# Moving the first weight-block sums of each FFN pair (X1 and X4) from the vector engine to the GpSimd queue

A Trainium2 kernel in raw Bass, reviewed for correctness before it was run.

## The reference

~~~python
import math
import jax, jax.numpy as jnp
from jax import lax
import numpy as np
D_MODEL = 1024
BATCH = 1
SEQ = 512
DEPTH = 2
DEC_BATCH = 8
DEC_SEQ = 8
PAST_LEN = 1024
PAGE_SIZE = 128
N_A = DEPTH // 2
N_B = DEPTH - N_A
D_RNN = D_MODEL
LRU_BW = 256
LRU_BLOCKS = D_RNN // LRU_BW
CONV_W = 4
LRU_C = 8.0
HEAD_DIM = 64
N_HEADS = D_MODEL // HEAD_DIM
N_KV = max(1, N_HEADS // 8)
GROUP = N_HEADS // N_KV
WINDOW = 128
D_FF = ((8 * D_MODEL // 3 + 127) // 128) * 128
EPS = 1e-6
NEG = -1e30
kernel_name = 'yoco_hawk_swa_sink_alibi_decoder'
def rms_norm(x, g):
    xf = x.astype(jnp.float32)
    y = xf * lax.rsqrt(jnp.mean(xf * xf, axis=-1, keepdims=True) + EPS)
    return (y * g.astype(jnp.float32)).astype(x.dtype)
def swiglu(x, w_gu, w_down):
    gu = x @ w_gu
    return (jax.nn.silu(gu[..., :D_FF]) * gu[..., D_FF:]) @ w_down
def alibi_slopes():
    return jnp.exp2(-8.0 * jnp.arange(1, N_HEADS + 1, dtype=jnp.float32) / N_HEADS)
def causal_conv(x, prefix, w, b):
    xe = jnp.concatenate([prefix.astype(x.dtype), x], axis=1)
    t = x.shape[1]
    y = b + sum(xe[:, k:k + t] * w[k] for k in range(CONV_W))
    return y, xe[:, xe.shape[1] - (CONV_W - 1):]
def block_diag(x, w, b):
    xb = x.reshape(x.shape[:-1] + (LRU_BLOCKS, LRU_BW))
    y = jnp.einsum('btnc,ncd->btnd', xb, w.astype(jnp.float32))
    return y.reshape(x.shape) + b.astype(jnp.float32)
def rg_lru(x, h0, w_a, b_a, w_x, b_x, lam):
    xf = x.astype(jnp.float32)
    r = jax.nn.sigmoid(block_diag(xf, w_a, b_a))
    i = jax.nn.sigmoid(block_diag(xf, w_x, b_x))
    log_a = -LRU_C * r * jax.nn.softplus(-lam.astype(jnp.float32))
    a = jnp.exp(log_a)
    u = jnp.sqrt(-jnp.expm1(2.0 * log_a)) * (i * xf)
    u = u.at[:, 0].add(a[:, 0] * h0.astype(jnp.float32))
    def combine(left, right):
        al, bl = left
        ar, br = right
        return al * ar, ar * bl + br
    _, h = lax.associative_scan(combine, (a, u), axis=1)
    return h, h[:, -1]
def recurrent_block(x, h0, buf0, w_in, conv_w, conv_b, w_a, b_a, w_x, b_x, lam, w_out):
    proj = x @ w_in
    gate, xr = proj[..., :D_RNN], proj[..., D_RNN:]
    xc, buf = causal_conv(xr, buf0, conv_w, conv_b)
    h, h_last = rg_lru(xc, h0, w_a, b_a, w_x, b_x, lam)
    y = (h.astype(x.dtype) * jax.nn.gelu(gate)) @ w_out
    return y, h_last.astype(x.dtype), buf
def window_attention(q, k, v, q_pos, k_pos, sinks):
    b, n, tq = q.shape[:3]
    qg = q.reshape(b, n, tq, N_KV, GROUP, HEAD_DIM)
    s = jnp.einsum('bnqkgd,bnskd->bnkgqs', qg, k).astype(jnp.float32) * (HEAD_DIM ** -0.5)
    diff = q_pos[:, :, None] - k_pos[:, None, :]
    valid = (diff >= 0) & (diff < WINDOW) & (k_pos[:, None, :] >= 0)
    slopes = alibi_slopes().reshape(N_KV, GROUP)
    bias = -slopes[None, :, :, None, None] * diff.astype(jnp.float32)[:, None, None]
    s = jnp.where(valid[:, None, None], s + bias, NEG)
    sink = sinks.astype(jnp.float32).reshape(N_KV, GROUP)[:, :, None, None]
    m = jnp.maximum(jnp.max(s, axis=-1, keepdims=True), sink)
    p = jnp.exp(s - m)
    p = p / (jnp.sum(p, axis=-1, keepdims=True) + jnp.exp(sink - m))
    o = jnp.einsum('bnkgqs,bnskd->bnqkgd', p.astype(v.dtype), v)
    return o.reshape(b, n, tq, N_HEADS * HEAD_DIM)
def prompt_window_attention(q, k, v, sinks):
    b, t = q.shape[:2]
    nb = t // WINDOW
    qb = q.reshape(b, nb, WINDOW, N_HEADS, HEAD_DIM)
    def band(z):
        zb = z.reshape(b, nb, WINDOW, N_KV, HEAD_DIM)
        prev = jnp.concatenate([jnp.zeros_like(zb[:, :1]), zb[:, :-1]], axis=1)
        return jnp.concatenate([prev, zb], axis=2)
    start = jnp.arange(nb, dtype=jnp.int32)[:, None] * WINDOW
    q_pos = start + jnp.arange(WINDOW, dtype=jnp.int32)[None]
    k_pos = start - WINDOW + jnp.arange(2 * WINDOW, dtype=jnp.int32)[None]
    o = window_attention(qb, band(k), band(v), q_pos, k_pos, sinks)
    return o.reshape(b, t, N_HEADS * HEAD_DIM)
def sample_window_attention(q, k_all, v_all, sinks):
    b, tq = q.shape[:2]
    tk = k_all.shape[1]
    q_pos = PAST_LEN + jnp.arange(tq, dtype=jnp.int32)
    k_pos = PAST_LEN + tq - tk + jnp.arange(tk, dtype=jnp.int32)
    o = window_attention(q.reshape(b, 1, tq, N_HEADS, HEAD_DIM), k_all[:, None], v_all[:, None],
                         q_pos[None], k_pos[None], sinks)
    return o.reshape(b, tq, N_HEADS * HEAD_DIM)
def trunk(x, rg_h0, rg_buf0, cache_k, cache_v, p):
    rg_h, rg_buf = [], []
    k_att = v_att = new_k = new_v = None
    for l in range(DEPTH):
        x = x + 0.5 * swiglu(rms_norm(x, p['ffn1_norm'][l]), p['ffn1_w_gu'][l], p['ffn1_w_down'][l])
        hn = rms_norm(x, p['mix_norm'][l])
        if l < N_A:
            y, hl, bl = recurrent_block(hn, rg_h0[l], rg_buf0[l], p['rg_w_in'][l], p['rg_conv_w'][l],
                                        p['rg_conv_b'][l], p['rg_w_a'][l], p['rg_b_a'][l], p['rg_w_x'][l],
                                        p['rg_b_x'][l], p['rg_lambda'][l], p['rg_w_out'][l])
            rg_h.append(hl)
            rg_buf.append(bl)
        else:
            j = l - N_A
            q = hn @ p['attn_w_q'][j]
            if cache_k is None:
                o = prompt_window_attention(q, k_att, v_att, p['attn_sinks'][j])
            else:
                o = sample_window_attention(q, k_att, v_att, p['attn_sinks'][j])
            y = o @ p['attn_w_o'][j]
        x = x + y
        x = x + 0.5 * swiglu(rms_norm(x, p['ffn2_norm'][l]), p['ffn2_w_gu'][l], p['ffn2_w_down'][l])
        if l == N_A - 1:
            b, t = x.shape[:2]
            kv = rms_norm(x, p['kv_norm']) @ p['w_kv']
            k = kv[..., :N_KV * HEAD_DIM].reshape(b, t, N_KV, HEAD_DIM)
            v = kv[..., N_KV * HEAD_DIM:].reshape(b, t, N_KV, HEAD_DIM)
            if cache_k is None:
                wb = min(WINDOW, t)
                k_att, v_att = k, v
            else:
                wb = cache_k.shape[1]
                k_att = jnp.concatenate([cache_k.astype(k.dtype), k], axis=1)
                v_att = jnp.concatenate([cache_v.astype(v.dtype), v], axis=1)
            new_k = k_att[:, k_att.shape[1] - wb:]
            new_v = v_att[:, v_att.shape[1] - wb:]
    y = rms_norm(x, p['final_norm'])
    return y, jnp.stack(rg_h), jnp.stack(rg_buf), new_k, new_v
def setup_inputs(seed: int = 0) -> dict:
    key = jax.random.key(seed)
    ks = iter(jax.random.split(key, 40))
    f32 = jnp.float32
    def nrm(shape, scale):
        return jax.random.normal(next(ks), shape, f32) * scale
    win_buf = min(WINDOW, PAST_LEN)
    a0 = jax.random.uniform(next(ks), (N_A, D_RNN), f32, 0.9, 0.999)
    s0 = a0 ** (1.0 / LRU_C)
    lam = jnp.log(s0) - jnp.log1p(-s0)
    return {
        'x_prompt': nrm((BATCH, SEQ, D_MODEL), 1.0),
        'x_sample': nrm((DEC_BATCH, DEC_SEQ, D_MODEL), 1.0),
        'state_rg_h': nrm((N_A, DEC_BATCH, D_RNN), 0.5),
        'state_rg_conv': nrm((N_A, DEC_BATCH, CONV_W - 1, D_RNN), 1.0),
        'cache_k': nrm((DEC_BATCH, win_buf, N_KV, HEAD_DIM), 1.0),
        'cache_v': nrm((DEC_BATCH, win_buf, N_KV, HEAD_DIM), 1.0),
        'ffn1_norm': 1.0 + nrm((DEPTH, D_MODEL), 0.01),
        'ffn1_w_gu': nrm((DEPTH, D_MODEL, 2 * D_FF), D_MODEL ** -0.5),
        'ffn1_w_down': nrm((DEPTH, D_FF, D_MODEL), D_FF ** -0.5),
        'mix_norm': 1.0 + nrm((DEPTH, D_MODEL), 0.01),
        'ffn2_norm': 1.0 + nrm((DEPTH, D_MODEL), 0.01),
        'ffn2_w_gu': nrm((DEPTH, D_MODEL, 2 * D_FF), D_MODEL ** -0.5),
        'ffn2_w_down': nrm((DEPTH, D_FF, D_MODEL), D_FF ** -0.5),
        'rg_w_in': nrm((N_A, D_MODEL, 2 * D_RNN), D_MODEL ** -0.5),
        'rg_conv_w': nrm((N_A, CONV_W, D_RNN), CONV_W ** -0.5),
        'rg_conv_b': nrm((N_A, D_RNN), 0.01),
        'rg_w_a': nrm((N_A, LRU_BLOCKS, LRU_BW, LRU_BW), LRU_BW ** -0.5),
        'rg_b_a': nrm((N_A, D_RNN), 0.01),
        'rg_w_x': nrm((N_A, LRU_BLOCKS, LRU_BW, LRU_BW), LRU_BW ** -0.5),
        'rg_b_x': nrm((N_A, D_RNN), 0.01),
        'rg_lambda': lam,
        'rg_w_out': nrm((N_A, D_RNN, D_MODEL), D_RNN ** -0.5),
        'kv_norm': 1.0 + nrm((D_MODEL,), 0.01),
        'w_kv': nrm((D_MODEL, 2 * N_KV * HEAD_DIM), D_MODEL ** -0.5),
        'attn_w_q': nrm((N_B, D_MODEL, N_HEADS * HEAD_DIM), D_MODEL ** -0.5),
        'attn_sinks': nrm((N_B, N_HEADS), 1.0),
        'attn_w_o': nrm((N_B, N_HEADS * HEAD_DIM, D_MODEL), (N_HEADS * HEAD_DIM) ** -0.5),
        'final_norm': 1.0 + nrm((D_MODEL,), 0.01),
    }
def reference(x_prompt, x_sample, state_rg_h, state_rg_conv, cache_k, cache_v,
              ffn1_norm, ffn1_w_gu, ffn1_w_down, mix_norm, ffn2_norm, ffn2_w_gu, ffn2_w_down,
              rg_w_in, rg_conv_w, rg_conv_b, rg_w_a, rg_b_a, rg_w_x, rg_b_x, rg_lambda, rg_w_out,
              kv_norm, w_kv, attn_w_q, attn_sinks, attn_w_o, final_norm):
    p = dict(ffn1_norm=ffn1_norm, ffn1_w_gu=ffn1_w_gu, ffn1_w_down=ffn1_w_down, mix_norm=mix_norm,
             ffn2_norm=ffn2_norm, ffn2_w_gu=ffn2_w_gu, ffn2_w_down=ffn2_w_down,
             rg_w_in=rg_w_in, rg_conv_w=rg_conv_w, rg_conv_b=rg_conv_b, rg_w_a=rg_w_a, rg_b_a=rg_b_a,
             rg_w_x=rg_w_x, rg_b_x=rg_b_x, rg_lambda=rg_lambda, rg_w_out=rg_w_out,
             kv_norm=kv_norm, w_kv=w_kv, attn_w_q=attn_w_q, attn_sinks=attn_sinks, attn_w_o=attn_w_o,
             final_norm=final_norm)
    b = x_prompt.shape[0]
    h0 = jnp.zeros((N_A, b, D_RNN), x_prompt.dtype)
    buf0 = jnp.zeros((N_A, b, CONV_W - 1, D_RNN), x_prompt.dtype)
    y_prompt, p_h, p_conv, p_k, p_v = trunk(x_prompt, h0, buf0, None, None, p)
    y_sample, s_h, s_conv, s_k, s_v = trunk(x_sample, state_rg_h, state_rg_conv, cache_k, cache_v, p)
    return (y_prompt, y_sample, p_h, p_conv, p_k, p_v, s_h, s_conv, s_k, s_v)
_drawn_inputs = setup_inputs
def setup_inputs(seed=0):
    import zlib
    import numpy as np
    out = dict(_drawn_inputs(seed))
    spreads = {}
    factors = {'ffn1_norm': 8.0,
     'mix_norm': 16.37,
     'ffn2_norm': 27.992,
     'rg_b_a': 40.622,
     'rg_b_x': 35.471,
     'kv_norm': 127.086,
     'final_norm': 200.0,
     'rg_conv_b': 4.651,
     'attn_sinks': 64.0}
    for name, (base, spread) in spreads.items():
        noise = np.random.default_rng([zlib.crc32(name.encode()), seed]).standard_normal(out[name].shape)
        drawn = base * np.exp(spread * noise) if base else spread * noise
        out[name] = __import__('jax').numpy.asarray(drawn.astype(out[name].dtype))
    for name, factor in factors.items():
        out[name] = (out[name] * factor).astype(out[name].dtype)
    return out
~~~

## The kernel before

This version passed the check below.

Parts that the change does not touch are left out, as marked.

~~~python
from contextlib import ExitStack
import concourse.bass as bass
from concourse import mybir
F32 = mybir.dt.float32
F32R = mybir.dt.float32r
ALU = mybir.AluOpType
ACT = mybir.ActivationFunctionType
AX_X = mybir.AxisListType.X
P = 128
D_MODEL, SEQ, DEC_BATCH, DEC_SEQ = 1024, 512, 8, 8
NS = DEC_BATCH * DEC_SEQ
NT = SEQ + NS
HT = NT // 2
KD = D_MODEL // P
FT = 22
HF = FT // 2
CONV_W = 4
HEAD_DIM, N_HEADS, N_KV = 64, 16, 2
WINDOW = 128
NBLK = SEQ // WINDOW
NKEY = WINDOW + NS
EPS = 1e-6
PRE = CONV_W - 1
SEG = PRE + DEC_SEQ
NE = PRE + SEQ + DEC_BATCH * SEG
NP = NE - PRE
S0 = SEQ + PRE
NSTATE = 1 + PRE + DEC_BATCH * (1 + PRE)
(V_F1A, V_F1B, V_MA, V_MB, V_F2A, V_F2B, V_KV, V_FIN,
 V_CW, V_CB, V_BA, V_BX, V_LAM, N_VEC) = (0, 1, 2, 3, 4, 5, 6, 7, 8, 12, 13, 14, 15, 16)
N_PAIR = KD // 2
X_BLOCKS = 7
# ... lines 33 to 35 left out
BW = 4 * P
CHUNKS = ((0, 8), (8, 16), (16, 22))
NORD = (0, 4, 1, 5, 2, 6, 3, 7)
PORDER = ((0, 1, 2, 3), (0, 1, 2, 3), (3, 0, 1, 2), (0, 1, 2, 3))
STD_BLOCK = (0, 2, 5, 7)
# ... lines 41 to 77 left out
def build(nc, A):
    base, KT, ACT_JOBS, RUNS = plan()
    NJ = len(KT)
# ... lines 81 to 90 left out
    with ExitStack() as ctx:
        def sb(name, shape, dt=F32):
            return ctx.enter_context(nc.sbuf_tensor(name, shape, dt))
        def sem(name):
            return ctx.enter_context(nc.semaphore(name))
        XW = N_PAIR * X_BLOCKS * HT
        x = sb("x", [P, KD, NT])
        SHARED = (("xs_hi", XW), ("xs_lo", XW), ("act_hi", KD * NT), ("act_lo", KD * NT), ("gw", 2 * 7 * BW))
        with ExitStack() as plain:
            xs_hi_f, xs_lo_f, act_hi_f, act_lo_f, gw_f = (
                plain.enter_context(nc.sbuf_tensor(name + "_f", [P, n], F32)) for name, n in SHARED)
        xs_hi, xs_lo, act_hi, act_lo, gw = (sb(name, [P, n], F32R) for name, n in SHARED)
        raw = sb("raw", [P, 10 * BW])
        g_hi = gw[:, 0:7 * BW]
        g_lo = gw[:, 7 * BW:14 * BW]
        w_hi = sb("w_hi", [P, 2, D_MODEL], F32R)
        w_lo = sb("w_lo", [P, 2, D_MODEL], F32R)
# ... lines 108 to 116 left out
        TW = 8 * HT
        temp = sb("temp", [P, TW])
        KW = 1792
        keep = sb("keep", [P, KW])
        ps = ctx.enter_context(nc.psum_tensor("ps", [P, 8, 512], F32))
# ... lines 122 to 133 left out
        X_TEMPS = ([x_temp, act_temp[2], act_temp[3], x_temp], [x_temp] * 4,
# ... lines 135 to 143 left out
        XT = KD * NT
        take = region(temp, TW)
        xe = take(2 * NE).rearrange("p (a n) -> p a n", a=2)
        tmp0 = take(NP)
        take = region(gw_f[:, :], 14 * BW)
        xc = take(4 * NP).rearrange("p (a n) -> p a n", a=4)
        rr = take(2 * NP).rearrange("p (a n) -> p a n", a=2)
# ... lines 151 to 167 left out
        alibi = ssum[:, 0:512].rearrange("p (a n) -> p a n", a=2)
        take = region(gw_f[:, :], 14 * BW)
        q_p = take(KD * SEQ).rearrange("p (m n) -> p m n", m=KD)
        prob = [take(4 * 256), take(4 * 256)]
# ... lines 172 to 190 left out
        raw_landed = [sem(f"raw_landed{i}") for i in range(4)]
        pair_landed = [sem(f"pair_landed{i}") for i in range(2)]
        stored = sem("stored")
        side_stored = sem("side_stored")
# ... lines 195 to 218 left out
        x43_lo_made = sem("x43_lo_made")
        x14_made = sem("x14_made")
        x2_made = sem("x2_made")
        x3_made = sem("x3_made")
# ... lines 223 to 286 left out
        FFN_GAIN = [V_F1A, V_F2A, V_F1B, V_F2B]
        MIX_GAIN = [V_MA, V_KV, V_MB]
        FFN_STAT = [0, 2, None, 5]
        Y_DVE = 5
        Y_STORES = ((0, 2), (2, Y_DVE), (Y_DVE, KD))
        Y_ORDER = (0, 5, 1, 2, 6, 3, 4, 7)
# ... lines 293 to 306 left out
        def gv(s, first, n=1, step=1):
            v = s.rearrange("p (b n) -> p b n", n=BW)
            return v[:, first:first + (n - 1) * step + 1:step, :]
        def pair_raw(g, first, n=1, step=1):
            return gv(raw, 5 * (g % 2) + first, n, step)
        R_X1, R_A21, R_A22, R_A11, R_A12 = range(5)
        def std_raw(j):
            at = BW * STD_BLOCK[slot_of[j]]
            return raw[:, at:at + KT[j] * P]
        def xb(s, p, first, n=1):
# ... lines 317 to 326 left out
        EVEN = ((0, HT), (HT, HT))
        BLOCKS = ((0, 256), (256, 320))
        PADDED = ((0, NP // 2), (NP // 2, NP // 2))
# ... lines 330 to 342 left out
        def pairs_of(f, c):
            u0, u1 = CHUNKS[c]
            return FT * f + u0, FT * f + u1, base["dn", f, c]
        block = ctx.enter_context(nc.Block())
        @block.sync
        def _(sp):
            def load_pair(g):
                f, u = divmod(g, FT)
                gate_row, up_row = (A["w_gu"][2 * FT * f + 2 * u + i] for i in range(2))
                for row, at in ((gate_row, R_A11), (up_row, R_A21)):
                    sp.dma_start(pair_raw(g, at, 2), row.rearrange("p (b n) -> p b n", b=2)).then_inc(
                        pair_landed[g % 2], 16)
            def pair(g, g0, c0):
                if g - g0 >= 2:
# ... lines 357 to 743 left out
        def _(act):
# ... lines 745 to 752 left out
            def hi_a(g):
                act.wait_ge(pair_landed[g % 2], 32 * (g // 2 + 1))
                if g:
                    act.wait_ge(p2_done, g)
                nc.scalar.activation(gv(g_hi, A11, 2), pair_raw(g, R_A11, 2), ACT.Copy).then_inc(a_hi_made, 1)
            def hi_a22(g):
                if g:
                    act.wait_ge(p4_done, g)
                nc.scalar.activation(gv(g_hi, A22), pair_raw(g, R_A22), ACT.Copy).then_inc(a22_hi_made, 1)
            def hi_x12(g):
                act.wait_ge(x2_made, g + 1)
                if g:
                    act.wait_ge(p6_done, g)
                nc.scalar.activation(gv(g_hi, X1, 2), pair_raw(g, R_X1, 2, 3), ACT.Copy).then_inc(x12_hi_made, 1)
            def hi_x43(g):
                act.wait_ge(x3_made, g + 1)
                if g:
                    act.wait_ge(p7_done, g)
                nc.scalar.activation(gv(g_hi, X4, 2), pair_raw(g, R_A21, 2, 3), ACT.Copy).then_inc(x43_hi_made, 1)
            def snap_v2(g):
                act.wait_ge(p7_done, g + 1)
# ... lines 774 to 865 left out
            def mixer_out(j0, f, stat):
                for m in range(KD):
                    prep_next(j0 + m)
                    if m == 5:
                        hi_a(FT * f)
                    if m == 6:
                        hi_x12(FT * f)
                    i = m // 2
                    act.wait_ge(dve_evac, evac(j0 + m))
# ... lines 875 to 1007 left out
            def key_value():
                j, f, g = base["kv"], 2, FT * 2
                hi_a(g)
                act.wait_ge(job_done, j)
# ... lines 1012 to 1060 left out
                                     scale=params[:, V_FIN, m:m + 1]).then_inc(x_scaled, 1)
        @block.vector
        def _(dve):
            chain = [0]
            def mark(ins):
                chain[0] += 1
                ins.then_inc(dve_chain, 1)
                return chain[0]
            def own(ins):
                dve.wait_ge(dve_chain, mark(ins))
            def sub(out, a, b, made):
                nc.vector.tensor_tensor(out, a, b, ALU.subtract).then_inc(made, 1)
            def prep(c):
                dve.wait_ge(hi_made, c + 1)
                sub(w_lo[:, c % 2, 0:KT[c] * P], std_raw(c), w_hi[:, c % 2, 0:KT[c] * P].bitcast(F32), lo_made)
            def prep_next(j):
                if j + 2 < run_of[j][1]:
                    prep(j + 2)
            def lo_a(g):
                dve.wait_ge(a_hi_made, g + 1)
                sub(gv(g_lo, A11, 2), pair_raw(g, R_A11, 2), gv(g_hi, A11, 2).bitcast(F32), a_lo_made)
            def lo_a22(g):
                dve.wait_ge(a22_hi_made, g + 1)
                sub(gv(g_lo, A22), pair_raw(g, R_A22), gv(g_hi, A22).bitcast(F32), a22_lo_made)
            def lo_x12(g):
                dve.wait_ge(x12_hi_made, g + 1)
                sub(gv(g_lo, X1, 2), pair_raw(g, R_X1, 2, 3), gv(g_hi, X1, 2).bitcast(F32), x12_lo_made)
            def lo_x43(g):
                dve.wait_ge(x43_hi_made, g + 1)
                sub(gv(g_lo, X4, 2), pair_raw(g, R_A21, 2, 3), gv(g_hi, X4, 2).bitcast(F32), x43_lo_made)
            def sum_x14(g):
                dve.wait_ge(pair_landed[g % 2], 32 * (g // 2 + 1))
                nc.vector.tensor_tensor(pair_raw(g, R_X1, 2), pair_raw(g, R_A21).broadcast_to([P, 2, BW]),
                                        pair_raw(g, R_A22, 2), ALU.add).then_inc(x14_made, 1)
            def sum_x23(g):
                dve.wait_ge(x14_made, g + 1)
                dve.wait_ge(a_lo_made, g + 1)
                nc.vector.tensor_tensor(pair_raw(g, R_A11), pair_raw(g, R_X1), pair_raw(g, R_A11),
                                        ALU.add).then_inc(x2_made, 1)
                dve.wait_ge(x2_made, g + 1)
                nc.vector.tensor_tensor(pair_raw(g, R_A12), pair_raw(g, R_A11), pair_raw(g, R_A12),
                                        ALU.add).then_inc(x3_made, 1)
            def gate_out_of(g):
                dve.wait_ge(p2_done, g + 1)
                dve.wait_ge(p3_done, g + 1)
                dve.wait_ge(snap1_made, g + 1)
                dve.wait_ge(snapv1_made, g + 1)
                if g:
                    dve.wait_ge(hid_ready, g)
                b = bank_a(g) + 1
                nc.vector.tensor_tensor(two(y), ps[:, b:b + 2, 0:HT], two(s12), ALU.add).then_inc(y_sum_made, 1)
                dve.wait_ge(y_sum_made, g + 1)
                nc.vector.tensor_tensor(y, y, rstd[:, :], ALU.mult).then_inc(y_scaled, 1)
            def up_second(g):
                dve.wait_ge(snapv2_made, g + 1)
                dve.wait_ge(snap5_made, g + 1)
                nc.vector.tensor_tensor(c22, s7, s5, ALU.add).then_inc(c22_made, 1)
            def hidden(g):
                dve.wait_ge(silu_made, g + 1)
                dve.wait_ge(c22_made, g + 1)
                nc.vector.tensor_tensor(y[:, HT:NT], y[:, HT:NT], c22, ALU.mult)
                dve.wait_ge(p4_done, g + 1)
                nc.vector.tensor_tensor(y[:, 0:HT], ps[:, bank_a(g), 0:HT], y[:, 0:HT], ALU.mult).then_inc(hid_made, 1)
            def hid_lo(g, tile):
                dve.wait_ge(hid_hi_made, g + 1)
                sub(act_tile(act_lo, tile), y, act_tile(act_hi, tile).bitcast(F32), hid_ready)
            def window(g, g0, g1, c0):
                if g > g0:
                    gate_out_of(g - 1)
                lo_x43(g)
                if g > g0:
                    up_second(g - 1)
                    hidden(g - 1)
                lo_a22(g)
                if g + 1 < g1:
                    sum_x14(g + 1)
                    lo_a(g + 1)
                else:
                    prep(c0)
                if g > g0:
                    hid_lo(g - 1, g - 1 - g0)
                if g + 1 < g1:
                    sum_x23(g + 1)
                    lo_x12(g + 1)
                else:
                    prep(c0 + 1)
            def ffn(f, s, stat_in, stat_out):
                for c in range(len(CHUNKS)):
                    g0, g1, c0 = pairs_of(f, c)
                    for g in range(g0, g1):
                        window(g, g0, g1, c0)
                        if c == 0 and g == g0 and stat_in is not None:
                            invert(stat_in)
                        if f == 2 and c == 0 and g == g0 + 1:
                            keep_values()
                    gate_out_of(g1 - 1)
                    up_second(g1 - 1)
                    hidden(g1 - 1)
                    hid_lo(g1 - 1, g1 - 1 - g0)
                    last = c == len(CHUNKS) - 1
                    for m in range(KD):
                        j, n = c0 + m, NORD[m]
                        acc = ps2(j % 2)
                        dve.wait_ge(job_done, j + 1)
                        own(nc.vector.scalar_tensor_tensor(acc, acc, -0.5, two(rstd[:, :]), ALU.mult, ALU.mult))
                        if j:
                            dve.wait_ge(dve_evac, evac(j - 1))
                        nc.vector.tensor_tensor(two(x[:, n, :]), acc, two(x[:, n, :]), ALU.add).then_inc(dve_evac, 1)
                        prep_next(j)
                        if last:
                            split_x(s, m, stat_out)
                        elif m == 5:
                            sum_x14(g1)
                            lo_a(g1)
                            sum_x23(g1)
                        elif m == 6:
                            lo_x12(g1)
                    if f == c == 0:
                        lru_constants()
            def x_sums(f, i):
                t = X_TEMPS[f][i]
                dve.wait_ge(xg_made, 2 * (N_PAIR * f + i + 1))
                own(nc.vector.tensor_tensor(t[:, T1:T3 + 1, :], t[:, B11:B22 + 1:2, :],
                                            t[:, B12:B12 + 1, :].broadcast_to([P, 2, HT]), ALU.subtract))
                own(nc.vector.scalar_tensor_tensor(t[:, T2, :], t[:, B22, :], -1.0, t[:, T1, :],
                                                   ALU.mult, ALU.subtract))
                nc.vector.scalar_tensor_tensor(t[:, T4, :], t[:, T2, :], -1.0, t[:, B21, :],
                                               ALU.mult, ALU.subtract).then_inc(cmb_sums, 1)
            def x_lo(f, i):
                p, t = PORDER[f][i], X_TEMPS[f][i]
                n = 2 * (N_PAIR * f + i)
                dve.wait_ge(cmb_hi, n + 1)
                sub(xb(xs_lo, p, B11, 3), t[:, B11:B11 + 3, :], xb(xs_hi, p, B11, 3).bitcast(F32), cmb_ready)
                dve.wait_ge(cmb_hi, n + 2)
                sub(xb(xs_lo, p, T1, 4), t[:, T1:T1 + 4, :], xb(xs_hi, p, T1, 4).bitcast(F32), cmb_ready)
            def split_x(s, m, stat):
                n = NORD[m]
                if s is not None:
                    dve.wait_ge(xs_hi_made, KD * s + m + 1)
                    nc.vector.scalar_tensor_tensor(xs_at(xs_lo, n), x[:, n, :], params[:, MIX_GAIN[s], n:n + 1],
                                                   xs_at(xs_hi, n).bitcast(F32), ALU.mult,
                                                   ALU.subtract).then_inc(xs_ready, 1)
                if stat is not None:
                    add_square(m, stat)
            def add_square(m, stat):
                dve.wait_ge(sq_made, KD * (stat - 1) + m + 1)
                if m >= 2:
                    dve.wait_ge(ss_added, (KD - 1) * (stat - 1) + m - 1)
                if m >= 1 and (stat, m) != (6, KD - 1):
                    nc.vector.tensor_tensor(ssum[:, :], ssum[:, :], sq[:, m % 2, :], ALU.add).then_inc(ss_added, 1)
            def invert(stat):
                dve.wait_ge(std_made, stat + 1)
                nc.vector.reciprocal(rstd[:, :], std).then_inc(rstd_made, 1)
                dve.wait_ge(rstd_made, stat + 1)
            def mixer_out(j0, f, stat):
                g = FT * f
                for m in range(KD):
                    j, n = j0 + m, NORD[m]
                    dve.wait_ge(job_done, j + 1)
                    dve.wait_ge(dve_evac, evac(j - 1))
                    nc.vector.tensor_tensor(two(x[:, n, :]), ps2(j % 2), two(x[:, n, :]),
                                            ALU.add).then_inc(dve_evac, 1)
                    prep_next(j)
                    if m % 2:
                        x_sums(f, m // 2)
                        x_lo(f, m // 2)
                    if m == 6:
                        sum_x23(g)
                        lo_x12(g)
                    add_square(m, stat)
                    if m == 5:
                        sum_x14(g)
                        lo_a(g)
            def lru_constants():
                v = params[:, V_LAM, :]
                nc.vector.scalar_tensor_tensor(lam[:, 0, :], v, -1.0, v, ALU.mult, ALU.max).then_inc(lam_abs, 1)
                dve.wait_ge(lam_exp, 1)
                own(nc.vector.tensor_scalar(lam[:, 2, :], lam[:, 1, :], 2.0, None, ALU.add))
                own(nc.vector.reciprocal(lam[:, 3, :], lam[:, 2, :]))
                own(nc.vector.tensor_tensor(lam[:, 2, :], lam[:, 1, :], lam[:, 3, :], ALU.mult))
                own(nc.vector.tensor_tensor(lam[:, 3, :], lam[:, 2, :], lam[:, 2, :], ALU.mult))
                own(nc.vector.tensor_scalar(lam[:, 4, :], lam[:, 3, :], 1.0 / 17, None, ALU.mult))
                for k in range(7, 0, -1):
                    own(nc.vector.scalar_tensor_tensor(lam[:, 4, :], lam[:, 4, :], 1.0 / (2 * k + 1), lam[:, 3, :],
                                                       ALU.add, ALU.mult))
                own(nc.vector.scalar_tensor_tensor(lam[:, 5, :], lam[:, 4, :], 1.0, lam[:, 2, :], ALU.add, ALU.mult))
                own(nc.vector.tensor_scalar(lam[:, 4, :], v, -1.0, 0.0, ALU.mult, ALU.max))
                own(nc.vector.scalar_tensor_tensor(lam[:, 3, :], lam[:, 5, :], 2.0, lam[:, 4, :], ALU.mult, ALU.add))
                nc.vector.tensor_scalar(decay, lam[:, 3, :], -8.0, None, ALU.mult)
                nc.vector.tensor_scalar(ndecay, lam[:, 3, :], 8.0, None, ALU.mult).then_inc(decay_ready, 1)
            def recurrent():
                nc.vector.memset(xe[:, :, 0:PRE], 0.0)
                dve.wait_ge(state_loaded, 16)
                def evacuate_x(m, j):
                    r = m % 2
                    dve.wait_ge(job_done, j + 1)
                    if m >= 2:
                        dve.wait_ge(conv_saved, m - 1)
                    nc.vector.tensor_copy(seg(xe[:, r, :], 0, PRE),
                                          st_in[:, m, DEC_BATCH:].rearrange("p (b k) -> p b k", b=DEC_BATCH))
                    nc.vector.tensor_tensor(xe[:, r, PRE:S0].rearrange("p (a n) -> p a n", a=2),
                                            ps2(j % 2, 256), rstd[:, 0:SEQ].rearrange("p (a n) -> p a n", a=2),
# ... lines 1263 to 1267 left out
                def conv(m):
# ... lines 1269 to 1272 left out
                    own(nc.vector.tensor_scalar(xc[:, m % 4, :], xe[:, r, 0:NP], params[:, V_CW, m:m + 1],
                                                params[:, V_CB, m:m + 1], ALU.mult, ALU.add))
                    for k in range(1, CONV_W):
                        ins = nc.vector.scalar_tensor_tensor(xc[:, m % 4, :], xe[:, r, k:k + NP],
                                                             params[:, V_CW + k, m:m + 1], xc[:, m % 4, :],
                                                             ALU.mult, ALU.add)
                        if k < CONV_W - 1:
                            own(ins)
# ... lines 1281 to 1290 left out
                def square_of_multiplier(m):
                    r = m % 2
                    dve.wait_ge(tanh_made, m + 1)
                    dve.wait_ge(a2_made, m + 1)
                    nc.vector.scalar_tensor_tensor(tt[:, r, :], tmp[r], 1.0, tt[:, r, :], ALU.add,
                                                   ALU.mult).then_inc(m2_made, 1)
                def scan(m):
# ... lines 1298 to 1307 left out
                    nc.vector.tensor_tensor_scan(hh[r], rr[:, r, :], ii[:, r, :], 0.0, ALU.mult,
                                                 ALU.add).then_inc(h_made, 1)
                def gated(m):
                    r = m % 2
# ... lines 1312 to 1328 left out
                conv_input(0)
                conv_input(1)
                rest_conv(1)
                for n in range(KD // 2):
                    a, b = 2 * n, 2 * n + 1
                    if n + 1 < KD // 2:
                        conv_input(a + 2)
                        conv_input(b + 2)
                    prep_next(base["ax", n])
                    if n:
                        rest_y(a - 2)
                        rest_y(b - 2)
                    if n + 1 < KD // 2:
                        rest_conv(b + 2)
                    square_of_multiplier(a)
                    square_of_multiplier(b)
                    evacuate_gate(a, base["gate", a])
                    prep_next(base["gate", a])
                    scan(a)
                    scan(b)
                    evacuate_gate(b, base["gate", b])
                    prep_next(base["gate", b])
                    gated(a)
                    gated(b)
                rest_y(KD - 2)
                rest_y(KD - 1)
            def hseg(v):
                return v[:, S0 - PRE:NP].rearrange("p (b s) -> p b s", b=DEC_BATCH)[:, :, PRE:SEG]
            def key_value():
                j, f, g = base["kv"], 2, FT * 2
                sum_x14(g)
                lo_a(g)
                for i in range(N_PAIR):
                    x_sums(f, i)
                invert(3)
                dve.wait_ge(side_stored, 16 * 3)
                dve.wait_ge(job_done, j + 1)
                for h in range(N_KV):
                    r = slice(64 * h, 64 * h + 64)
                    ins = nc.vector.tensor_tensor(two(kdup[r, h, :]), ps[r, 2 * (j % 2):2 * (j % 2) + 2, 0:HT],
                                                  two(rstd[r, :]), ALU.mult)
                ins.then_inc(dve_evac, 1)
                sum_x23(g)
                x_lo(f, 0)
                lo_x12(g)
                x_lo(f, 1)
                dve.wait_ge(job_done, j + 2)
                nc.vector.tensor_tensor(two(v_t), ps2((j + 1) % 2), two(rstd[:, :]), ALU.mult).then_inc(dve_evac, 1)
                x_lo(f, 2)
                x_lo(f, 3)
            def keep_values():
                dve.wait_ge(v_turned, 1)
                nc.vector.tensor_copy(v_tok[:, 0:NBLK, :].rearrange("p b n -> p (b n)"), ps[:, 6, :])
                nc.vector.tensor_copy(v_tok[0:NS, NBLK, :], ps[0:NS, 7, 0:P]).then_inc(v_tok_made, 1)
            def attention():
                j0 = base["q"]
                scale = HEAD_DIM ** -0.5
                by_seq = lambda v: v.rearrange("p (b t) -> p b t", b=DEC_BATCH)
                dve.wait_ge(att_loaded, 16 * 5)
                dve.wait_ge(misc_loaded, 32)
                for m in range(KD):
# ... lines 1390 to 1428 left out
            def maximum(h):
# ... lines 1430 to 1433 left out
                for b in range(NBLK):
                    c = 0 if b else P
                    v = two_banks[:, 256 * b + c:256 * (b + 1)]
                    ins = nc.vector.tensor_tensor_reduce(v, v, alibi[:, h % 2, c:], 1.0, sinks[:, h:h + 1], ALU.add,
                                                         ALU.max, neg_max[:, o + b:o + b + 1])
                own(ins)
                nc.vector.tensor_scalar(neg_max[:, o:o + 4], neg_max[:, o:o + 4], -1.0, None,
                                        ALU.mult).then_inc(max_made, 1)
            def normalise(h):
                o = 4 * (h % 2)
                dve.wait_ge(exp_made, h + 1)
                own(nc.vector.tensor_tensor(inv_den[:, o:o + 4], row_sum[:, o:o + 4], sink_exp[:, o:o + 4], ALU.add))
                own(nc.vector.reciprocal(inv_den[:, o:o + 4], inv_den[:, o:o + 4]))
                for b in range(NBLK):
# ... lines 1448 to 1451 left out
            def sample_maximum(s):
                seqs = slice(4 * s, 4 * s + 4)
                pairs = lambda v: v.rearrange("p (c a) n -> p c a n", a=2)
                for g in range(N_KV):
                    r = slice(64 * g, 64 * g + 64)
                    b0 = (4, 0)[g] + 2 * s
                    dve.wait_ge(sample_scored, 2 * s + g + 1)
                    src = ps[r, b0:b0 + 2, 0:2 * NKEY].rearrange("p c (a n) -> p c a n", a=2)
                    dst = pairs(s_s[r, seqs, :])
                    nc.vector.tensor_tensor(dst[:, :, :, 0:WINDOW], src[:, :, :, 0:WINDOW],
                                            bias_c[r, :].unsqueeze(1).unsqueeze(1).broadcast_to([64, 2, 2, WINDOW]), ALU.add)
                    ins = nc.vector.tensor_tensor(dst[:, :, :, WINDOW:NKEY], src[:, :, :, WINDOW:NKEY],
                                                  pairs(bias_n[r, seqs, :]), ALU.add)
                ins.then_inc(bias_added, 1)
                dve.wait_ge(bias_added, s + 1)
                own(nc.vector.tensor_reduce(neg_max[:, seqs], s_s[:, seqs, :], AX_X, ALU.max))
                nc.vector.tensor_scalar(neg_max[:, seqs], neg_max[:, seqs], sinks[:, N_HEADS:N_HEADS + 1], -1.0,
                                        ALU.max, ALU.mult).then_inc(sample_max, 1)
            def sample_normalise(s):
                seqs = slice(4 * s, 4 * s + 4)
                dve.wait_ge(sample_exp, s + 1)
                own(nc.vector.tensor_tensor(inv_den[:, seqs], row_sum[:, seqs], sink_exp[:, seqs], ALU.add))
                own(nc.vector.reciprocal(inv_den[:, seqs], inv_den[:, seqs]))
                nc.vector.tensor_tensor(s_s[:, seqs, :], s_s[:, seqs, :],
                                        inv_den[:, seqs].unsqueeze(2).broadcast_to([P, 4, NKEY]),
                                        ALU.mult).then_inc(sample_prob, 1)
            def rest_o(m):
                dve.wait_ge(o_hi_made, m + 1)
                t = slice(m * NT, m * NT + SEQ)
                nc.vector.tensor_tensor(act_lo[:, t], ps[:, 2 + m % 2, :], act_hi[:, t].bitcast(F32),
                                        ALU.subtract).then_inc(att_ready, 1)
            for i in range(N_PAIR):
                x_sums(0, i)
                x_lo(0, i)
                if i == 0:
                    sum_x14(0)
                    lo_a(0)
                    sum_x23(0)
                if i == 1:
                    lo_x12(0)
            ffn(0, 0, 0, 1)
            invert(1)
            recurrent()
            mixer_out(base["wout"], 1, 2)
            ffn(1, 1, 2, 3)
            key_value()
            ffn(2, 2, None, 4)
            invert(4)
            attention()
            mixer_out(base["wo"], 3, 5)
            ffn(3, None, 5, 6)
            dve.wait_ge(std_made, 7)
            for half in range(2):
                t = slice(HT * half, HT * (half + 1))
                nc.vector.reciprocal(rstd[:, t], std[:, t]).then_inc(rstd_made, 1)
                dve.wait_ge(rstd_made, 7 + half)
                for m in range(Y_DVE):
                    nc.vector.scalar_tensor_tensor(x[:, m, t], x[:, m, t], params[:, V_FIN, m:m + 1], rstd[:, t],
                                                   ALU.mult, ALU.mult).then_inc(y_out, 1)
        @block.gpsimd
        def _(pool):
            pool.dma_start(ident[:, :], A["ident"]).then_inc(misc_loaded, 16)
            pool.dma_start(sinks[:, :], A["sinks"]).then_inc(misc_loaded, 16)
            pool.dma_start(A["ck_out"], A["cache_k"][:, DEC_SEQ:, :]).then_inc(side_stored, 16)
            pool.dma_start(A["cv_out"], A["cache_v"][:, DEC_SEQ:, :]).then_inc(side_stored, 16)
            pool.dma_start(st_in, A["st_in"]).then_inc(state_loaded, 16)
            def save_conv(m):
                r = m % 2
                pool.wait_ge(dve_evac, evac(base["xr", m]))
                nc.gpsimd.tensor_copy(st_out[:, m, 1:1 + PRE], xe[:, r, SEQ:SEQ + PRE])
                nc.gpsimd.tensor_copy(
                    st_out[:, m, 1 + PRE + DEC_BATCH:].rearrange("p (b k) -> p b k", b=DEC_BATCH),
                    seg(xe[:, r, :], DEC_SEQ, PRE)).then_inc(conv_saved, 1)
            def save_h(m):
                pool.wait_ge(h_made, m + 1)
                last = SEQ + PRE + DEC_SEQ - 1
                nc.gpsimd.tensor_copy(st_out[:, m, 0:1], hh[m % 2][:, SEQ - 1:SEQ])
                nc.gpsimd.tensor_copy(
                    st_out[:, m, 1 + PRE:1 + PRE + DEC_BATCH],
                    hh[m % 2][:, last:last + SEG * (DEC_BATCH - 1) + 1:SEG]).then_inc(h_saved, 1)
            save_conv(0)
            save_conv(1)
            for n in range(KD // 2):
                if n + 1 < KD // 2:
                    save_conv(2 * n + 2)
                    save_conv(2 * n + 3)
                for m in (2 * n, 2 * n + 1):
                    pool.wait_ge(act_evac, 2 * m + 2)
                    pool.wait_ge(xc_made, m + 1)
                    nc.gpsimd.tensor_tensor(ii[:, m % 2, :], ii[:, m % 2, :], xc[:, m % 4, :],
                                            ALU.mult).then_inc(ix_made, 1)
                save_h(2 * n)
                save_h(2 * n + 1)
            pool.wait_ge(h_saved, KD)
            pool.wait_ge(conv_saved, KD)
            pool.dma_start(A["st_out"], st_out).then_inc(side_stored, 16)
            pool.wait_ge(dve_evac, evac(base["kv"]))
            for g in range(N_KV):
                ins = nc.gpsimd.tensor_copy(kdup[64 * (1 - g):64 * (1 - g) + 64, g, :], kdup[64 * g:64 * g + 64, g, :])
            ins.then_inc(k_dup_made, 1)
            pool.wait_ge(dve_evac, evac(base["kv"] + 1))
            keep = slice(SEQ - WINDOW, NT)
            for g in range(N_KV):
                pool.dma_start(A["k_new"][64 * g:64 * g + 64, :], kdup[64 * g:64 * g + 64, g, keep]).then_inc(side_stored, 16)
            pool.dma_start(A["v_new"], v_t[:, keep]).then_inc(side_stored, 16)
            pool.wait_ge(side_stored, 16 * 6)
            pool.wait_ge(p4_done, FT * 3)
            pool.dma_start(dist, A["dist"]).then_inc(att_loaded, 16)
            pool.dma_start(bias_c, A["bias_c"]).then_inc(att_loaded, 16)
            pool.dma_start(bias_n, A["bias_n"]).then_inc(att_loaded, 16)
            pool.dma_start(kc, A["k_cT"]).then_inc(att_loaded, 16)
            pool.dma_start(vc, A["cache_v"].rearrange("b s n -> s b n")).then_inc(att_loaded, 16)
            pool.wait_ge(att_loaded, 16 * 5)
            pool.wait_ge(stat_sum, 5)
            pool.wait_ge(k_dup_made, 1)
            for h in range(N_HEADS):
                if h >= 2:
                    pool.wait_ge(max_made, h - 1)
                nc.gpsimd.tensor_scalar(alibi[:, h % 2, :], dist, 2.0 ** (-8.0 * (h + 1) / N_HEADS), None,
                                        ALU.mult).then_inc(alibi_made, 1)
            pool.wait_ge(x_scaled, KD - Y_DVE)
            for half in range(2):
                pool.wait_ge(rstd_made, 7 + half)
                t = slice(HT * half, HT * (half + 1))
                for m in range(Y_DVE, KD):
                    nc.gpsimd.tensor_tensor(x[:, m, t], x[:, m, t], rstd[:, t], ALU.mult).then_inc(y_out_pool, 1)
def kernel(**inputs):
    import numpy as np
    import concourse.bacc as bacc
    from concourse.bass_utils import run_bass_kernel_spmd
    a = {k: np.asarray(v) for k, v in inputs.items()}
    f32 = np.float32
    def chunks(w):
        k, n = w.shape
        return w.reshape(k // P, P, n // P, P).transpose(2, 1, 0, 3).reshape(n // P, P, k)
    gu, dn = [], []
    for l in range(2):
        for which in ("ffn1", "ffn2"):
            g = chunks(a[f"{which}_w_gu"][l]).reshape(2, FT, P, D_MODEL)
            gu.append(g.transpose(1, 0, 2, 3).reshape(2 * FT, P, D_MODEL))
            w = a[f"{which}_w_down"][l]
            for half in range(2):
                dn.append(chunks(w[half * HF * P:(half + 1) * HF * P]))
    w_in = chunks(a["rg_w_in"][0])
    ax = np.stack([a["rg_w_a"][0], a["rg_w_x"][0]])
    ax = ax.reshape(2, 4, 2, P, 2, P).transpose(1, 3, 4, 0, 2, 5).reshape(4, P, D_MODEL)
    rec = [w_in[KD:KD + 2]]
    for n in range(KD // 2):
        rec += [w_in[KD + 2 * n + 2:KD + 2 * n + 4], ax[n:n + 1], w_in[2 * n:2 * n + 2]]
    q, c = np.arange(P)[:, None], np.arange(2 * WINDOW)[None]
    diff = WINDOW + q - c
# ... lines 1603 to 1615 left out
    arrays = {
# ... lines 1617 to 1620 left out
        "eps": np.full((P, 1), EPS, f32),
        "sinks": np.concatenate([np.broadcast_to(sinks, (P, N_HEADS)), np.repeat(sinks, DEC_SEQ)[:, None]], axis=1),
        "st_in": states.reshape(KD, P, -1).transpose(1, 0, 2),
        "w_gu": np.concatenate(gu),
# ... lines 1625 to 1638 left out
    A = {}
    for name, v in arrays.items():
        arrays[name] = np.ascontiguousarray(v)
        A[name] = nc.dram_tensor(name, v.shape, F32, kind="ExternalInput").ap()
    for name, shape in outs.items():
        A[name] = nc.dram_tensor(name, shape, F32, kind="ExternalOutput").ap()
# ... lines 1645 to 1658 left out
~~~

## The change

Each gate/up weight pair needs the sums A21+A22 and A21+A11 before its Strassen-like products can be split into high and low parts. The change takes `sum_x14` off the busy vector engine and runs it on the mostly idle GpSimd engine. A new `sums_of(f)` issues the 22 sums of one FFN at the matching place in GpSimd's program. `pair_landed` still gates each sum, and `x14_made` now carries the result across to the vector engine.

~~~diff
--- before.py
+++ after.py
@@ -1087,12 +1087,8 @@
                 sub(gv(g_lo, X1, 2), pair_raw(g, R_X1, 2, 3), gv(g_hi, X1, 2).bitcast(F32), x12_lo_made)
             def lo_x43(g):
                 dve.wait_ge(x43_hi_made, g + 1)
                 sub(gv(g_lo, X4, 2), pair_raw(g, R_A21, 2, 3), gv(g_hi, X4, 2).bitcast(F32), x43_lo_made)
-            def sum_x14(g):
-                dve.wait_ge(pair_landed[g % 2], 32 * (g // 2 + 1))
-                nc.vector.tensor_tensor(pair_raw(g, R_X1, 2), pair_raw(g, R_A21).broadcast_to([P, 2, BW]),
-                                        pair_raw(g, R_A22, 2), ALU.add).then_inc(x14_made, 1)
             def sum_x23(g):
                 dve.wait_ge(x14_made, g + 1)
                 dve.wait_ge(a_lo_made, g + 1)
                 nc.vector.tensor_tensor(pair_raw(g, R_A11), pair_raw(g, R_X1), pair_raw(g, R_A11),
@@ -1132,9 +1128,8 @@
                     up_second(g - 1)
                     hidden(g - 1)
                 lo_a22(g)
                 if g + 1 < g1:
-                    sum_x14(g + 1)
                     lo_a(g + 1)
                 else:
                     prep(c0)
                 if g > g0:
@@ -1169,9 +1164,8 @@
                         prep_next(j)
                         if last:
                             split_x(s, m, stat_out)
                         elif m == 5:
-                            sum_x14(g1)
                             lo_a(g1)
                             sum_x23(g1)
                         elif m == 6:
                             lo_x12(g1)
@@ -1228,9 +1222,8 @@
                         sum_x23(g)
                         lo_x12(g)
                     add_square(m, stat)
                     if m == 5:
-                        sum_x14(g)
                         lo_a(g)
             def lru_constants():
                 v = params[:, V_LAM, :]
                 nc.vector.scalar_tensor_tensor(lam[:, 0, :], v, -1.0, v, ALU.mult, ALU.max).then_inc(lam_abs, 1)
@@ -1355,9 +1348,8 @@
             def hseg(v):
                 return v[:, S0 - PRE:NP].rearrange("p (b s) -> p b s", b=DEC_BATCH)[:, :, PRE:SEG]
             def key_value():
                 j, f, g = base["kv"], 2, FT * 2
-                sum_x14(g)
                 lo_a(g)
                 for i in range(N_PAIR):
                     x_sums(f, i)
                 invert(3)
@@ -1483,9 +1475,8 @@
             for i in range(N_PAIR):
                 x_sums(0, i)
                 x_lo(0, i)
                 if i == 0:
-                    sum_x14(0)
                     lo_a(0)
                     sum_x23(0)
                 if i == 1:
                     lo_x12(0)
@@ -1514,8 +1505,16 @@
             pool.dma_start(sinks[:, :], A["sinks"]).then_inc(misc_loaded, 16)
             pool.dma_start(A["ck_out"], A["cache_k"][:, DEC_SEQ:, :]).then_inc(side_stored, 16)
             pool.dma_start(A["cv_out"], A["cache_v"][:, DEC_SEQ:, :]).then_inc(side_stored, 16)
             pool.dma_start(st_in, A["st_in"]).then_inc(state_loaded, 16)
+            def sum_x14(g):
+                pool.wait_ge(pair_landed[g % 2], 32 * (g // 2 + 1))
+                nc.gpsimd.tensor_tensor(pair_raw(g, R_X1, 2), pair_raw(g, R_A21).broadcast_to([P, 2, BW]),
+                                        pair_raw(g, R_A22, 2), ALU.add).then_inc(x14_made, 1)
+            def sums_of(f):
+                for g in range(FT * f, FT * (f + 1)):
+                    sum_x14(g)
+            sums_of(0)
             def save_conv(m):
                 r = m % 2
                 pool.wait_ge(dve_evac, evac(base["xr", m]))
                 nc.gpsimd.tensor_copy(st_out[:, m, 1:1 + PRE], xe[:, r, SEQ:SEQ + PRE])
@@ -1544,8 +1543,9 @@
                 save_h(2 * n + 1)
             pool.wait_ge(h_saved, KD)
             pool.wait_ge(conv_saved, KD)
             pool.dma_start(A["st_out"], st_out).then_inc(side_stored, 16)
+            sums_of(1)
             pool.wait_ge(dve_evac, evac(base["kv"]))
             for g in range(N_KV):
                 ins = nc.gpsimd.tensor_copy(kdup[64 * (1 - g):64 * (1 - g) + 64, g, :], kdup[64 * g:64 * g + 64, g, :])
             ins.then_inc(k_dup_made, 1)
@@ -1554,8 +1554,9 @@
             for g in range(N_KV):
                 pool.dma_start(A["k_new"][64 * g:64 * g + 64, :], kdup[64 * g:64 * g + 64, g, keep]).then_inc(side_stored, 16)
             pool.dma_start(A["v_new"], v_t[:, keep]).then_inc(side_stored, 16)
             pool.wait_ge(side_stored, 16 * 6)
+            sums_of(2)
             pool.wait_ge(p4_done, FT * 3)
             pool.dma_start(dist, A["dist"]).then_inc(att_loaded, 16)
             pool.dma_start(bias_c, A["bias_c"]).then_inc(att_loaded, 16)
             pool.dma_start(bias_n, A["bias_n"]).then_inc(att_loaded, 16)
@@ -1568,8 +1569,9 @@
                 if h >= 2:
                     pool.wait_ge(max_made, h - 1)
                 nc.gpsimd.tensor_scalar(alibi[:, h % 2, :], dist, 2.0 ** (-8.0 * (h + 1) / N_HEADS), None,
                                         ALU.mult).then_inc(alibi_made, 1)
+            sums_of(3)
             pool.wait_ge(x_scaled, KD - Y_DVE)
             for half in range(2):
                 pool.wait_ge(rstd_made, 7 + half)
                 t = slice(HT * half, HT * (half + 1))
~~~

## The check

The check is the build for the chip, then a run in the instruction-level simulator with its race detector on. The run must end, and the outputs must be finite and agree with the reference within bounds. The ways it can end:

A. it passes
B. a data race: two accesses to the same memory (SBUF, PSUM or DRAM) that nothing orders, a PSUM bank conflict among them
C. a semaphore race: a wait that different increments can meet, or an increment or clear that is not ordered with a wait and can change what the wait sees
D. deadlock or hang: instructions wait on each other for ever, whether the build finds the cycle, the simulator stops, or the run times out
E. NaN or inf turns up in an output or on the way
F. wrong values: finite, but they differ from the reference by more than the check allows
G. a read of memory that was never written or still holds another tile's data, or an access out of bounds
H. the build refuses the kernel: no space, an operand or instruction that the hardware rules do not allow, or a check of the builder such as low-precision accumulation
I. the chip stops the program with an error

## The review, before the run

**Data hazards on `raw`.** `sum_x14(g)` reads blocks 1, 2 and 3 of slot `g % 2` and writes blocks 0 and 1.
- Read after load: `pool.wait_ge(pair_landed[g % 2], 32 * (g // 2 + 1))` covers both 16-count DMAs. Pair g+2 cannot add to that count early, because its load must follow `lo_x43(g)`, which follows x14(g).
- `sum_x23` overwrites block 3 (A11), which GpSimd reads. It first waits `x14_made >= g + 1`, so this is ordered.
- `hi_x12` and `hi_x43` read blocks 0, 1, 3 and 4 after `x2_made` and `x3_made`, which follow x14 transitively.
- Block 0 (5 in slot 1) is not written by the pair DMA. It must still be protected from earlier readers. Those readers are `sum_x23`, `hi_x12` and `lo_x12` of pair g-2, which also read the reloaded block 3, and standard jobs at `STD_BLOCK` 0 or 5. The visible chunk sizes make such jobs at least 6·128 columns, so they spill into block 1 or 6, which the DMA reloads. A load safe for those blocks makes block 0 or 5 safe too. The sync-engine waits are not shown, but the earlier version needed them.
- In-place A21: block 1 is rewritten in the second half of the pattern, element by element, after its last use. This is safe.

**Operands.** GpSimd touches only SBUF here, in fp32, so the engine is legal. The arithmetic is the same fp32 add.

**Queue order on GpSimd.** This deserves the least trust. GpSimd is in order and already has blocking waits, so each `sums_of(f)` must be reachable before the vector engine needs its first sum.
- f = 0: only DMA issues come before it. `sum_x23(0)` waits for 1 and gets it.
- f = 1: it follows the `h_saved`/`conv_saved` waits and the `st_out` issue, all satisfied by `recurrent()`. `mixer_out(base["wout"], 1, 2)` needs 23 later. This is fine. After it `x14_made` is 44.
- f = 2: the first consumer is in the vector `key_value()`, where `g = FT * 2 = 44`. Its order is:
  1. K evacuation with `ins.then_inc(dve_evac, 1)`.
  2. `sum_x23(g)`, which waits `x14_made >= 45`.
  3. `x_lo(f, 0)`, `lo_x12(g)`, `x_lo(f, 1)`.
  4. V evacuation into `v_t`, with the second `dve_evac` increment.

  GpSimd's order after `sums_of(1)` is:
  1. Wait `evac(base["kv"])`, which is satisfied, then the `kdup` copies.
  2. `pool.wait_ge(dve_evac, evac(base["kv"] + 1))`, which needs the V evacuation.
  3. The `k_new` and `v_new` DMAs, then `side_stored` 96.
  4. `sums_of(2)`, which would raise `x14_made` to 45.

  The vector engine is held at 44 < 45 ahead of the V evacuation. GpSimd is held on that evacuation ahead of sum 44. Neither can move. No other instruction increments `x14_made`. The count behind `evac(kv + 1)` must include the `v_t` write, since it orders the `v_new` store. ACT then waits for `x2_made`, so the second FFN layer's pairs never start. The earlier version had `sum_x14(44)` on the vector engine at the top of `key_value()`, so this cycle did not exist.
- f = 3: it comes after the `alibi` loop, whose last wait is `max_made >= 14`. Pair 66 is wanted only in `mixer_out(base["wo"], 3, 5)`. That order would be fine.

**Timing of the failure.** FFN 0, the recurrent block and FFN 1 show no unordered access, so the stall should be the first event. A cure would be to issue sum 44 before the wait on `evac(kv + 1)`.

Chances: A 2%, B 3%, C 1%, D 91%, E 0.5%, F 1%, G 0.5%, H 1%, I 0%.

Forecast: D

## The result

The version deadlocked.

~~~text
DeadlockException: Deadlock detected!
simulate(): machine quiescent with 17 timeline(s) still parked — deadlock:
  core 0 I-18092: parked on SemWait { wait: SyncWait { sync_type: semaphore, id: 147, ant_name: Some("x2_made"), wait_mode: sem_ge_imm, wait_value: Some(45), wait_reg: None }, receive_overhead_ns: 4 }
  core 0 I-22089: parked on SemWait { wait: SyncWait { sync_type: semaphore, id: 146, ant_name: Some("x14_made"), wait_mode: sem_ge_imm, wait_value: Some(45), wait_reg: None }, receive_overhead_ns: 11 }
  core 0 I-24532: parked on SemWait { wait: SyncWait { sync_type: semaphore, id: 124, ant_name: Some("dve_evac"), wait_mode: sem_ge_imm, wait_value: Some(74), wait_reg: None }, receive_overhead_ns: 8 }
  core 0 I-421: parked on SemWait { wait: SyncWait { sync_type: semaphore, id: 141, ant_name: Some("a22_lo_made"), wait_mode: sem_ge_imm, wait_value: Some(45), wait_reg: None }, receive_overhead_ns: 0 }
  core 0 I-8703: parked on DeviceAcquire { device: Engine { engine: PE, component: WAIT_STAGE }, role: OTHER, parts: DeviceParts { mask: 65535, mode: 0 } }
  core 0 I-8703: parked on SemWait { wait: SyncWait { sync_type: semaphore, id: 137, ant_name: Some("cmb_ready"), wait_mode: sem_ge_imm, wait_value: Some(17), wait_reg: None }, receive_overhead_ns: 29 }
  core 0 I-8704: parked on DeviceAcquire { device: Engine { engine: PE, component: WAIT_STAGE }, role: OTHER, parts: DeviceParts { mask: 65535, mode: 0 } }
  core 0 I-8705: parked on DeviceAcquire { device: Engine { engine: PE, component: WAIT_STAGE }, role: OTHER, parts: DeviceParts { mask: 65535, mode: 0 } }
  core 0 I-8706: parked on DeviceAcquire { device: Engine { engine: PE, component: WAIT_STAGE }, role: OTHER, parts: DeviceParts { mask: 65535, mode: 0 } }
  core 0 I-8707: parked on DeviceAcquire { device: Engine { engine: PE, component: WAIT_STAGE }, role: OTHER, parts: DeviceParts { mask: 65535, mode: 0 } }
  core 0 I-8708: parked on DeviceAcquire { device: Engine { engine: PE, component: WAIT_STAGE }, role: OTHER, parts: DeviceParts { mask: 65535, mode: 0 } }
  core 0 I-8711: parked on DeviceAcquire { device: Engine { engine: PE, component: WAIT_STAGE }, role: OTHER, parts: DeviceParts { mask: 65535, mode: 0 } }
  Core 0: DVE waits for PL, PL waits for DVE.
  Core 0: DVE is stuck at I-22089 (EventSemaphore, just before kernel.py:1094): x14_made (Sem146) is 44 and must be >= 45. PL I-24537 (TensorTensor, kernel.py:1511) would add 1, but comes 4 instructions after I-24532, where PL is stuck; 43 more instructions would add to it.
[cut]
~~~

## The repair

A later version passed the same check. Against the failing version:

~~~diff
--- before.py
+++ after.py
@@ -1505,20 +1505,21 @@
             pool.dma_start(sinks[:, :], A["sinks"]).then_inc(misc_loaded, 16)
             pool.dma_start(A["ck_out"], A["cache_k"][:, DEC_SEQ:, :]).then_inc(side_stored, 16)
             pool.dma_start(A["cv_out"], A["cache_v"][:, DEC_SEQ:, :]).then_inc(side_stored, 16)
             pool.dma_start(st_in, A["st_in"]).then_inc(state_loaded, 16)
             def sum_x14(g):
                 pool.wait_ge(pair_landed[g % 2], 32 * (g // 2 + 1))
                 nc.gpsimd.tensor_tensor(pair_raw(g, R_X1, 2), pair_raw(g, R_A21).broadcast_to([P, 2, BW]),
                                         pair_raw(g, R_A22, 2), ALU.add).then_inc(x14_made, 1)
             def sums_of(f):
-                for g in range(FT * f, FT * (f + 1)):
+                for g in range(FT * f + (f == 2), FT * (f + 1)):
                     sum_x14(g)
+                pool.wait_ge(x14_made, FT * (f + 1))
             sums_of(0)
             def save_conv(m):
                 r = m % 2
                 pool.wait_ge(dve_evac, evac(base["xr", m]))
                 nc.gpsimd.tensor_copy(st_out[:, m, 1:1 + PRE], xe[:, r, SEQ:SEQ + PRE])
                 nc.gpsimd.tensor_copy(
                     st_out[:, m, 1 + PRE + DEC_BATCH:].rearrange("p (b k) -> p b k", b=DEC_BATCH),
                     seg(xe[:, r, :], DEC_SEQ, PRE)).then_inc(conv_saved, 1)
             def save_h(m):
@@ -1539,29 +1540,32 @@
                     pool.wait_ge(xc_made, m + 1)
                     nc.gpsimd.tensor_tensor(ii[:, m % 2, :], ii[:, m % 2, :], xc[:, m % 4, :],
                                             ALU.mult).then_inc(ix_made, 1)
                 save_h(2 * n)
                 save_h(2 * n + 1)
             pool.wait_ge(h_saved, KD)
             pool.wait_ge(conv_saved, KD)
             pool.dma_start(A["st_out"], st_out).then_inc(side_stored, 16)
             sums_of(1)
+            sum_x14(FT * 2)
+            pool.wait_ge(x14_made, FT * 2 + 1)
             pool.wait_ge(dve_evac, evac(base["kv"]))
             for g in range(N_KV):
                 ins = nc.gpsimd.tensor_copy(kdup[64 * (1 - g):64 * (1 - g) + 64, g, :], kdup[64 * g:64 * g + 64, g, :])
             ins.then_inc(k_dup_made, 1)
             pool.wait_ge(dve_evac, evac(base["kv"] + 1))
             keep = slice(SEQ - WINDOW, NT)
             for g in range(N_KV):
                 pool.dma_start(A["k_new"][64 * g:64 * g + 64, :], kdup[64 * g:64 * g + 64, g, keep]).then_inc(side_stored, 16)
             pool.dma_start(A["v_new"], v_t[:, keep]).then_inc(side_stored, 16)
+            pool.wait_ge(k_dup_made, 1)
+            sums_of(2)
             pool.wait_ge(side_stored, 16 * 6)
-            sums_of(2)
             pool.wait_ge(p4_done, FT * 3)
             pool.dma_start(dist, A["dist"]).then_inc(att_loaded, 16)
             pool.dma_start(bias_c, A["bias_c"]).then_inc(att_loaded, 16)
             pool.dma_start(bias_n, A["bias_n"]).then_inc(att_loaded, 16)
             pool.dma_start(kc, A["k_cT"]).then_inc(att_loaded, 16)
             pool.dma_start(vc, A["cache_v"].rearrange("b s n -> s b n")).then_inc(att_loaded, 16)
             pool.wait_ge(att_loaded, 16 * 5)
             pool.wait_ge(stat_sum, 5)
             pool.wait_ge(k_dup_made, 1)
~~~

## Which parts matter

Each of these was run through the same check:

- only the part of the repair at lines 1514 to 1516 (from `for g in range(FT * f, FT * (f + 1)):`) of the failing version: deadlocked, as before
- only the part of the repair at lines 1548 to 1548 (from `pool.wait_ge(dve_evac, evac(base["kv"]))`) of the failing version: failed with a data race ("RaceCondition: Serialization hazard (Pool instruction with Q7 core 0 reading SBUF partitions 64-79 then Pool instruction with Q7 core 4 reading SBUF partitions 64-79): the earlier instruction is Pool instruction #98 and engine Pool is only synchronized with Pool instructions through #96 when the current instruction issues; two Q7 cores both reading, or both writing, the same 16 SBUF partitions at the same time can corrupt data and hang the Pool engine (seen on trn2 hardware). Make the Pool engine wait for the earlier instruction's completion before it is")
- only the part of the repair at lines 1557 to 1558 (from `pool.wait_ge(side_stored, 16 * 6)`) of the failing version: deadlocked, as before
- the repair without its part at lines 1514 to 1516 (from `for g in range(FT * f, FT * (f + 1)):`) of the failing version: failed with a data race ("RaceCondition: Single-core race (core 0) / WRITE(raw) without proper synchronization with prior op READ(raw) which is DVE instruction #974, but this WRITE is only synchronized with DVE instructions through #969. / Prior Instruction I-22114 : DVE TensorTensor wait:S[x43_hi_made]>=45 out=[dt.float32r@gw_set+6144:[[7168, 128], [1, 1024]]] in=[dt.float32@raw_set+512:[[5120, 128], [1536, 2], [1, 512]], dt.float32@gw_set+2560:[[7168, 128], [1, 1024]]] op=AluOpType.subtract  update:S[x43_lo_made]++1")
- the repair without its part at lines 1548 to 1548 (from `pool.wait_ge(dve_evac, evac(base["kv"]))`) of the failing version: deadlocked, as before
- the repair without its part at lines 1557 to 1558 (from `pool.wait_ge(side_stored, 16 * 6)`) of the failing version: failed with a data race ("RaceCondition: Serialization hazard (Pool instruction with Q7 core 0 reading SBUF partitions 64-79 then Pool instruction with Q7 core 4 reading SBUF partitions 64-79): the earlier instruction is Pool instruction #98 and engine Pool is only synchronized with Pool instructions through #96 when the current instruction issues; two Q7 cores both reading, or both writing, the same 16 SBUF partitions at the same time can corrupt data and hang the Pool engine (seen on trn2 hardware). Make the Pool engine wait for the earlier instruction's completion before it is")

## Why

**The fault.** The change moved `sum_x14` into GpSimd's program, but placed `sums_of(2)` too late there.

- Vector engine, in `key_value()`: K evacuation with `ins.then_inc(dve_evac, 1)`, then `sum_x23(g)` with `g = FT * 2` = 44, then `x_lo(f, 0)`, `lo_x12(g)`, `x_lo(f, 1)`, then the V evacuation into `v_t` with the next `dve_evac` increment.
- GpSimd: `sums_of(1)`, the `evac(base["kv"])` wait, the `kdup` copies, `pool.wait_ge(dve_evac, evac(base["kv"] + 1))`, three stores, the `side_stored` wait, then `sums_of(2)`.

`sum_x23(44)` waits for `x14_made` 45. `sums_of(0)` and `sums_of(1)` give 44, and number 45 lies behind GpSimd's wait for the V evacuation. That evacuation lies behind `sum_x23(44)` on the vector engine.

The dump agrees. `x14_made` is 44 and must be 45. The first missing increment and "43 more" make 44, which is the two groups of 22 not yet issued. GpSimd waits for `dve_evac` 74. The visible increments are 24 + 8 + 24 + 2 = 58. The remaining 16 fit one per `xr` and `gate` job, so 74 is taken as `evac(kv + 1)`; `evac` itself is left out.

The other engines stop as a consequence. `hi_x12(44)` wants `x2_made` 45, and `cmb_ready` 17 is the first increment of `x_lo(2, 0)`, which follows `sum_x23(44)`.

**The repair.** All three parts are needed; no part alone passed, and dropping any one fails.

- `sum_x14(FT * 2)` before the `evac(base["kv"])` wait breaks the cycle. Without that part the kernel still deadlocks. Its companion `pool.wait_ge(x14_made, FT * 2 + 1)` orders that sum before the cross-half `kdup` copies. It has no run of its own.
- `(f == 2)` stops sum 44 from being made twice. Without that part, a write to `raw` races with the vector read that waits `x43_hi_made` 45, which is `lo_x43(44)` on blocks 1 and 4 of slot 0. The writer is taken to be the second sum 44, since its `pair_landed` wait is already met.
- `pool.wait_ge(k_dup_made, 1)` before `sums_of(2)` removes a second fault, which the deadlock had hidden. The `kdup` copy for `g = 1` reads partitions 64–127 and writes 0–63, so core 0 reads partitions 64–79. A 128-partition sum then has core 4 reading them, and nothing in between made GpSimd wait for the copy to complete. The old code had a `k_dup_made` wait before its next Pool arithmetic. That the copy and a sum are the two instructions named is read from the partition numbers.

These are cures and do not merely silence the check: sum 44 becomes reachable, is made once and completes before the copies, and the later sums are ordered after them.

**Not settled.** The closing `pool.wait_ge(x14_made, FT * (f + 1))` in `sums_of`, and the move of `sums_of(2)` ahead of the `side_stored` wait, were only run together with other lines. Nothing visible needs either one: the six `side_stored` DMAs do not depend on sums 45 and later, and the Pool arithmetic that comes next after each group stays on each core's own partitions. Dropping either one alone: not run.

## On a chip

The deadlock would hang a chip as well: both engines sit in semaphore waits that only the other can satisfy, and the Trainium skill's page "Debugging Trainium Hangs" names an unsatisfiable set of semaphore waits as a cause of hangs. For the Pool hazard behind it, the tool message itself says that it can corrupt data and hang the Pool engine, as seen on trn2 hardware.

## The review in hindsight

The forecast was right, and the deciding step was writing both engines' programs around `key_value()` in order: the vector engine "is held at 44 < 45 ahead of the V evacuation. GpSimd is held on that evacuation ahead of sum 44." The tool printed the same two waits and the same 44.

There is one real flaw, in the proposed cure: "A cure would be to issue sum 44 before the wait on `evac(kv + 1)`." The run with only the part that issues sum 44 early failed with a Pool serialization hazard. The review checked `raw` between engines, but did not check GpSimd's own instructions against each other. The code showed the hazard: `kdup[64 * (1 - g):64 * (1 - g) + 64, g, :]` is copied from the other 64 partitions, `sums_of(2)` follows, and the only `pool.wait_ge(k_dup_made, 1)` stands much later, before the `alibi` loop. The Trainium skill's page "GPSIMD Engine Reference" says that consecutive Pool instructions are not a barrier between Q7 cores.

The cure also did not say that `sums_of(2)` must then start at 45. The run without the part that does this, which also holds the closing `x14_made` wait, raced on `raw`.

## What to carry to other kernels

When work moves from one in-order engine queue to another, list the waits ahead of its new place and check that none of them depends on an instruction its consumer reaches only afterwards; count the semaphore at that point. On GpSimd, also look for neighbouring instructions that read or write across partitions, because a Pool instruction before or after them that touches the same partitions from a different Q7 core can need a semaphore wait in between. When one item is pulled out of a loop to break a cycle, take it out of the loop's range too.
